# Final RMSNorm of the last output half in the second FFN stage: ones-matrix PSUM sums and a wide reciprocal square root in place of the diagonal broadcast

A Trainium2 kernel in Tile, reviewed for correctness before it was run.

## The reference

~~~python
import math
import jax, jax.numpy as jnp
from jax import lax
import numpy as np
D_MODEL = 1024
BATCH = 1
SEQ = 1024
DEPTH = 1
GRID_W = 64
CTX_LEN = 256
N_HEADS_M = 4
D_MLSTM = 1024
HEAD_DIM_M = D_MLSTM // N_HEADS_M
MLSTM_CHUNK = 128
CONV_W = 3
N_GROUPS_S = 4
D_SGU = 1024
GROUP_DIM_S = D_SGU // N_GROUPS_S
SGU_CHUNK = 128
D_FF = 2816
N_MOD = 9
POS_BASE = 10000.0
F_BIAS_LO = 3.0
F_BIAS_HI = 6.0
EPS = 1e-6
PROJ_SIZES = (D_MLSTM, D_MLSTM, D_MLSTM, 4 * N_HEADS_M, D_MLSTM, D_SGU, D_SGU, D_MODEL, D_MODEL)
N_STATE_PIECES = 4
D_PROJ = sum(PROJ_SIZES)
kernel_name = 'hybrid_mlstm_sgu_macaron_block'
def rmsnorm(x, g):
    x32 = x.astype(jnp.float32)
    y = x32 * lax.rsqrt(jnp.mean(x32 * x32, axis=-1, keepdims=True) + EPS)
    return (y * g.astype(jnp.float32)).astype(x.dtype)
def modulate(x, shift, scale):
    return x * (1.0 + scale[:, None, :]) + shift[:, None, :]
def ffn_sublayer(h, shift, scale, gate, g, w_in, w_out):
    hn = modulate(rmsnorm(h, g), shift, scale)
    a, b = jnp.split(hn @ w_in, 2, axis=-1)
    y = (jax.nn.silu(a) * b) @ w_out
    return h + 0.5 * gate[:, None, :] * y
def grid_pos_emb(rows):
    t = jnp.arange(rows * GRID_W)
    r = (t // GRID_W).astype(jnp.float32)
    col = (t % GRID_W).astype(jnp.float32)
    quarter = D_MODEL // 4
    freqs = jnp.exp(-math.log(POS_BASE) * jnp.arange(quarter, dtype=jnp.float32) / quarter)
    ar = r[:, None] * freqs
    ac = col[:, None] * freqs
    return jnp.concatenate([jnp.sin(ar), jnp.cos(ar), jnp.sin(ac), jnp.cos(ac)], axis=-1)
def split_cols(p, sizes):
    out = []
    off = 0
    for s in sizes:
        out.append(p[..., off:off + s])
        off += s
    return out
def project(h, shift, scale, g, w_in, sizes):
    hn = modulate(rmsnorm(h, g), shift, scale)
    return split_cols(hn @ w_in[:, :sum(sizes)], sizes)
def short_conv(x, w, b):
    pad = CONV_W // 2
    s = x.shape[1]
    xp = jnp.pad(x, ((0, 0), (pad, pad), (0, 0)))
    return sum(xp[:, j:j + s] * w[j] for j in range(CONV_W)) + b
def to_heads(t):
    b, s, _ = t.shape
    return t.reshape(b, s, N_HEADS_M, HEAD_DIM_M).transpose(0, 2, 1, 3).astype(jnp.float32)
def mlstm_prep(q, k, v, gates, conv_w, conv_b, b_gates):
    qk = jax.nn.silu(short_conv(jnp.concatenate([q, k], axis=-1), conv_w, conv_b))
    q, k = jnp.split(qk, 2, axis=-1)
    q = to_heads(q) * HEAD_DIM_M ** -0.5
    k = to_heads(k)
    v = to_heads(v)
    gt = jnp.moveaxis((gates + b_gates).astype(jnp.float32), -1, 1)
    nh = N_HEADS_M
    fwd = (gt[:, :nh], jax.nn.log_sigmoid(gt[:, nh:2 * nh]))
    bwd = (gt[:, 2 * nh:3 * nh], jax.nn.log_sigmoid(gt[:, 3 * nh:]))
    return q, k, v, fwd, bwd
def zero_state(bsz):
    return (jnp.zeros((bsz, N_HEADS_M, HEAD_DIM_M, HEAD_DIM_M), jnp.float32),
            jnp.zeros((bsz, N_HEADS_M, HEAD_DIM_M), jnp.float32),
            jnp.zeros((bsz, N_HEADS_M), jnp.float32))
def mlstm_scan(q, k, v, li, lf, state, reverse, emit):
    if reverse:
        q, k, v = jnp.flip(q, 2), jnp.flip(k, 2), jnp.flip(v, 2)
        li, lf = jnp.flip(li, 2), jnp.flip(lf, 2)
    bsz, nh, s, dh = q.shape
    nc = s // MLSTM_CHUNK
    def to_chunks(t):
        return jnp.moveaxis(t.reshape(t.shape[:2] + (nc, MLSTM_CHUNK) + t.shape[3:]), 2, 0)
    tri = jnp.tril(jnp.ones((MLSTM_CHUNK, MLSTM_CHUNK), dtype=bool))
    def body(carry, xs):
        c_st, n_st, m_st = carry
        qc, kc, vc, lic, lfc = xs
        b = jnp.cumsum(lfc, axis=-1)
        g = b[..., -1]
        w = g[..., None] - b + lic
        m_new = jnp.maximum(g + m_st, jnp.max(w, axis=-1))
        ws = jnp.exp(w - m_new[..., None])
        decay = jnp.exp(g + m_st - m_new)
        c_new = decay[..., None, None] * c_st + jnp.einsum('bhsv,bhsk->bhvk', vc * ws[..., None], kc)
        n_new = decay[..., None] * n_st + jnp.einsum('bhs,bhsk->bhk', ws, kc)
        if not emit:
            return (c_new, n_new, m_new), None
        dm = b[..., :, None] - b[..., None, :] + lic[..., None, :]
        dm = jnp.where(tri, dm, -jnp.inf)
        a = b + m_st[..., None]
        m_t = jnp.maximum(a, jnp.max(dm, axis=-1))
        s_ts = jnp.einsum('bhtk,bhsk->bhts', qc, kc) * jnp.exp(dm - m_t[..., None])
        inter = jnp.exp(a - m_t)
        num = jnp.einsum('bhts,bhsv->bhtv', s_ts, vc) + inter[..., None] * jnp.einsum('bhvk,bhtk->bhtv', c_st, qc)
        den = jnp.sum(s_ts, axis=-1) + inter * jnp.einsum('bhk,bhtk->bht', n_st, qc)
        h = num / jnp.maximum(jnp.abs(den), jnp.exp(-m_t))[..., None]
        return (c_new, n_new, m_new), h
    state, hs = lax.scan(body, state, (to_chunks(q), to_chunks(k), to_chunks(v), to_chunks(li), to_chunks(lf)))
    if not emit:
        return None, state
    h = jnp.moveaxis(hs, 0, 2).reshape(bsz, nh, s, dh)
    if reverse:
        h = jnp.flip(h, 2)
    return h, state
def head_layernorm(h, g):
    mu = jnp.mean(h, axis=-1, keepdims=True)
    hc = h - mu
    y = hc * lax.rsqrt(jnp.mean(hc * hc, axis=-1, keepdims=True) + EPS)
    bsz, nh, s, dh = h.shape
    return y.transpose(0, 2, 1, 3).reshape(bsz, s, nh * dh) * g.astype(jnp.float32)
def spatial_gating(u, v, g, w_s, b_s):
    bsz, s, _ = v.shape
    nc = s // SGU_CHUNK
    vn = rmsnorm(v, g).reshape(bsz, nc, SGU_CHUNK, N_GROUPS_S, GROUP_DIM_S)
    mixed = jnp.einsum('gts,bnsgc->bntgc', w_s, vn) + jnp.swapaxes(b_s, 0, 1)[:, :, None]
    return u * mixed.reshape(bsz, s, D_SGU)
def merge_branches(pieces, h_m, g_head, g_sgu, w_s, b_s, w_a, w_b, w_o):
    o, u, vs, ga, gb = pieces
    y_a = jax.nn.sigmoid(o) * head_layernorm(h_m, g_head).astype(o.dtype)
    y_b = spatial_gating(jax.nn.gelu(u), jax.nn.gelu(vs), g_sgu, w_s, b_s)
    mixed = jax.nn.sigmoid(ga) * (y_a @ w_a) + jax.nn.sigmoid(gb) * (y_b @ w_b)
    return mixed @ w_o
def setup_inputs(seed: int = 0) -> dict:
    key = jax.random.key(seed)
    ks = jax.random.split(key, 28)
    f32 = jnp.float32
    L = DEPTH
    def nrm(k, shape, s):
        return jax.random.normal(k, shape, f32) * s
    def gain(k, shape):
        return 1.0 + 0.05 * jax.random.normal(k, shape, f32)
    i_bias = nrm(ks[10], (L, 2, N_HEADS_M), 0.1)
    f_bias = jnp.linspace(F_BIAS_LO, F_BIAS_HI, N_HEADS_M, dtype=f32) + nrm(ks[11], (L, 2, N_HEADS_M), 0.1)
    return {
        'x': nrm(ks[0], (BATCH, SEQ, D_MODEL), 1.0),
        'c': nrm(ks[1], (BATCH, D_MODEL), 1.0),
        'ctx': nrm(ks[2], (BATCH, CTX_LEN, D_MODEL), 1.0),
        'c_ctx': nrm(ks[3], (D_MODEL,), 1.0),
        'w_ada': nrm(ks[4], (L, D_MODEL, N_MOD * D_MODEL), 0.5 * D_MODEL ** -0.5),
        'b_ada': nrm(ks[5], (L, N_MOD * D_MODEL), 0.01),
        'g_ffn1': gain(ks[6], (L, D_MODEL)),
        'w_ffn1_in': nrm(ks[7], (L, D_MODEL, 2 * D_FF), D_MODEL ** -0.5),
        'w_ffn1_out': nrm(ks[8], (L, D_FF, D_MODEL), D_FF ** -0.5),
        'g_mix': gain(ks[9], (L, D_MODEL)),
        'w_in': nrm(ks[12], (L, D_MODEL, D_PROJ), D_MODEL ** -0.5),
        'b_gates': jnp.stack([i_bias, f_bias], axis=2).reshape(L, 4 * N_HEADS_M),
        'conv_qk_w': nrm(ks[13], (L, CONV_W, 2 * D_MLSTM), CONV_W ** -0.5),
        'conv_qk_b': nrm(ks[14], (L, 2 * D_MLSTM), 0.01),
        'g_head': gain(ks[15], (L, D_MLSTM)),
        'g_sgu': gain(ks[16], (L, D_SGU)),
        'w_s': nrm(ks[17], (L, N_GROUPS_S, SGU_CHUNK, SGU_CHUNK), SGU_CHUNK ** -0.5),
        'b_s': 1.0 + nrm(ks[18], (L, N_GROUPS_S, SGU_CHUNK), 0.1),
        'w_branch_a': nrm(ks[19], (L, D_MLSTM, D_MODEL), D_MLSTM ** -0.5),
        'w_branch_b': nrm(ks[20], (L, D_SGU, D_MODEL), D_SGU ** -0.5),
        'w_out': nrm(ks[21], (L, D_MODEL, D_MODEL), D_MODEL ** -0.5),
        'g_ffn2': gain(ks[22], (L, D_MODEL)),
        'w_ffn2_in': nrm(ks[23], (L, D_MODEL, 2 * D_FF), D_MODEL ** -0.5),
        'w_ffn2_out': nrm(ks[24], (L, D_FF, D_MODEL), D_FF ** -0.5),
        'g_final': gain(ks[25], (D_MODEL,)),
    }
def reference(x, c, ctx, c_ctx, w_ada, b_ada, g_ffn1, w_ffn1_in, w_ffn1_out, g_mix, w_in, b_gates,
              conv_qk_w, conv_qk_b, g_head, g_sgu, w_s, b_s, w_branch_a, w_branch_b, w_out,
              g_ffn2, w_ffn2_in, w_ffn2_out, g_final):
    rows = x.shape[1] // GRID_W
    bsz = x.shape[0]
    h = x + grid_pos_emb(rows).astype(x.dtype)[None]
    hc = ctx
    for layer in range(DEPTH):
        is_last = layer == DEPTH - 1
        mods = jnp.split(jax.nn.silu(c) @ w_ada[layer] + b_ada[layer], N_MOD, axis=-1)
        mods_c = jnp.split(jax.nn.silu(c_ctx)[None] @ w_ada[layer] + b_ada[layer], N_MOD, axis=-1)
        h = ffn_sublayer(h, mods[0], mods[1], mods[2], g_ffn1[layer], w_ffn1_in[layer], w_ffn1_out[layer])
        hc = ffn_sublayer(hc, mods_c[0], mods_c[1], mods_c[2], g_ffn1[layer], w_ffn1_in[layer], w_ffn1_out[layer])
        p_lat = project(h, mods[3], mods[4], g_mix[layer], w_in[layer], PROJ_SIZES)
        ctx_sizes = PROJ_SIZES[:N_STATE_PIECES] if is_last else PROJ_SIZES
        p_ctx = project(hc, mods_c[3], mods_c[4], g_mix[layer], w_in[layer], ctx_sizes)
        q_l, k_l, v_l, gf_l, gb_l = mlstm_prep(*p_lat[:N_STATE_PIECES], conv_qk_w[layer], conv_qk_b[layer], b_gates[layer])
        q_c, k_c, v_c, gf_c, gb_c = mlstm_prep(*p_ctx[:N_STATE_PIECES], conv_qk_w[layer], conv_qk_b[layer], b_gates[layer])
        state0 = zero_state(bsz)
        hcf, st_f = mlstm_scan(q_c, k_c, v_c, gf_c[0], gf_c[1], state0, False, not is_last)
        hcb, st_b = mlstm_scan(q_c, k_c, v_c, gb_c[0], gb_c[1], state0, True, not is_last)
        hlf, _ = mlstm_scan(q_l, k_l, v_l, gf_l[0], gf_l[1], st_f, False, True)
        hlb, _ = mlstm_scan(q_l, k_l, v_l, gb_l[0], gb_l[1], st_b, True, True)
        y_lat = merge_branches(p_lat[N_STATE_PIECES:], hlf + hlb, g_head[layer], g_sgu[layer], w_s[layer], b_s[layer],
                               w_branch_a[layer], w_branch_b[layer], w_out[layer])
        h = h + mods[5][:, None, :] * y_lat
        if not is_last:
            y_ctx = merge_branches(p_ctx[N_STATE_PIECES:], hcf + hcb, g_head[layer], g_sgu[layer], w_s[layer], b_s[layer],
                                   w_branch_a[layer], w_branch_b[layer], w_out[layer])
            hc = hc + mods_c[5][:, None, :] * y_ctx
            hc = ffn_sublayer(hc, mods_c[6], mods_c[7], mods_c[8], g_ffn2[layer], w_ffn2_in[layer], w_ffn2_out[layer])
        h = ffn_sublayer(h, mods[6], mods[7], mods[8], g_ffn2[layer], w_ffn2_in[layer], w_ffn2_out[layer])
    return rmsnorm(h, g_final)
_drawn_inputs = setup_inputs
def setup_inputs(seed=0):
    import zlib
    import numpy as np
    out = dict(_drawn_inputs(seed))
    spreads = {}
    factors = {'ctx': 8.0,
     'c_ctx': 6.7,
     'b_ada': 7.727,
     'g_ffn1': 8.0,
     'g_mix': 5.962,
     'conv_qk_w': 63.08,
     'conv_qk_b': 64.0,
     'g_head': 64.0,
     'g_sgu': 8.0,
     'b_s': 6.049,
     'g_ffn2': 8.0}
    for name, (base, spread) in spreads.items():
        noise = np.random.default_rng([zlib.crc32(name.encode()), seed]).standard_normal(out[name].shape)
        drawn = base * np.exp(spread * noise) if base else spread * noise
        out[name] = __import__('jax').numpy.asarray(drawn.astype(out[name].dtype))
    for name, factor in factors.items():
        out[name] = (out[name] * factor).astype(out[name].dtype)
    return out
~~~

## The kernel before

This version passed the check below.

Parts that the change does not touch are left out, as marked.

~~~python
from collections import deque
from contextlib import ExitStack
import numpy as np
import concourse.bass as bass
import concourse.tile as tile
from concourse import mybir
F32 = mybir.dt.float32
F32R = mybir.dt.float32r
I32 = mybir.dt.int32
AF = mybir.ActivationFunctionType
ALU = mybir.AluOpType
PSUM = bass.MemoryType.PSUM
DRAM = bass.MemoryType.DRAM
D = 1024
SEQ = 1024
CTX = 256
DFF = 2816
NH = 4
HD = 256
NKT = D // 128
NF = DFF // 128
EPS = 1e-6
BIG = 1e30
NFP = NF // 2
VEC = {}
# ... lines 26 to 32 left out
NVEC = _o
COST = lambda f: getattr(f, 'cost', 512)
MODG = lambda d: d % 2 == 0
RSEQ = (1, 2, 7, 4, 6, 5, 3)
# ... lines 37 to 41 left out
def _build(ctx, tc, nc, a, out):
    V, S, G, T = nc.vector, nc.scalar, nc.gpsimd, nc.tensor
    def pool(name, **kw):
        return ctx.enter_context(tc.tile_pool(name=name, bufs=1, reuse_waits="tile", **kw))
# ... lines 46 to 50 left out
    hsp = dr.tile([2, NKT, 128, 512], F32, name="hsp")
    ybsp, yasp, osp, gasp, gbsp, mbsp = (dr.tile([2, NKT, 128, 512], F32, name=n)
                                         for n in ("ybsp", "yasp", "osp", "gasp", "gbsp", "mbsp"))
    ksp, qsp, vsp, vnsp = (dr.tile([8, 128, 1024], F32, name=n) for n in ("ksp", "qsp", "vsp", "vnsp"))
    kcsp = dr.tile([8, 128, 256], F32, name="kcsp")
    vcsp = dr.tile([2, 128, 1024], F32, name="vcsp")
    scr = dr.tile([2, 64, 2, 128], F32, name="scr")
    srow = dr.tile([2, NH, 2, 8, 128], F32, name="srow")
    vec = cp.tile([128, NVEC], F32, name="vec")
    nc.sync.dma_start(vec, a["vec"])
    cst = cp.tile([128, 5, 128], F32, name="cst")
# ... lines 62 to 64 left out
    ones = cp.tile([128, 128], F32, name="ones")
    G.memset(ones, 1.0)
    onesr = cp.tile([128, 128], F32R, name="onesr")
    V.tensor_copy(onesr, ones)
    epst = cp.tile([128, 1], F32, name="epst")
    G.memset(epst, EPS)
    def vc(name, i):
        o = VEC[name][0] + i
# ... lines 73 to 76 left out
    def t2(name, dt=F32, shape=(128, 512)):
        return tp.tile(list(shape), dt, name=name, tag="t2", bufs=12)
    def mm_ps(name):
        return ps.tile([128, 512], F32, name=name, tag="mm", bufs=4)
    def sm_ps(name):
        return ps.tile([128, 512], F32, name=name, tag="sm", bufs=4)
    class Weights:
        def __init__(self, order, name):
            self.c = ExitStack()
            self.pool = self.c.enter_context(tc.tile_pool(name=name, bufs=1, reuse_waits="tile"))
# ... lines 87 to 90 left out
        def load(self):
            n, i, w = self.order.popleft()
            src = a[n][i]
            if self.n % 4 < 2:
                raw = self.pool.tile([128, w], F32, name="raw", tag="raw", bufs=2)
            else:
                raw = hnp.tile([128, w], F32, name="raw", tag="pg0" if self.n == 2 else "pg1", bufs=8)
            self.n += 1
            nc.sync.dma_start(raw, src)
            hl = self.pool.tile([128, 2, w], F32R, name="hl", tag="hl", bufs=3)
            last = split(hl, raw)
            self.ready.append((n, i, hl))
            self.held += 1
            return last
        def take(self, n, i):
            if not self.ready:
# ... lines 107 to 130 left out
    def mm3(pt, terms, first=True):
        n = len(terms) * 3
        i = 0
        for lh, ll, rh, rl in terms:
            for x, y in ((lh, rh), (lh, rl), (ll, rh)):
                T.matmul(pt, x, y, start=first and i == 0, stop=i == n - 1, skip_group_check=True)
                i += 1
            pump(rh.shape[-1])
# ... lines 139 to 142 left out
    def hnpage(tb, name):
        return hnp.tile([128, 2, 512], F32R, name=name, tag=f"pg{tb}", bufs=8)
    class Norm:
        act = False
        def __init__(self, h, nt, eng, alt=1):
            self.h, self.nt, self.eng, self.alt = h, nt, eng, alt
        def sq(self, d, first=None):
            nt = self.nt
            if d == 0 if first is None else first:
                self.acc = t2("acc")
                S.activation(self.acc[:, :nt], self.h[d], AF.Square)
            else:
                sq = t2("sq")
                S.activation(sq[:, :nt], self.h[d], AF.Square)
                (self.eng if d % self.alt == 0 else V).tensor_tensor(self.acc[:, :nt], self.acc[:, :nt], sq[:, :nt], ALU.add)
        def sums(self, nj):
            p4 = sm_ps("p4")
            for j in range(nj):
                T.matmul(p4[:, j:j + 1], self.acc[:, j * 128:(j + 1) * 128], ones[:, 0:1], start=True, stop=True)
            return p4
        def rstd(self):
            nj = self.nt // 128
            p4 = self.sums(nj)
            y = rsqrt(p4[:, :nj], nj, 1.0 / D, self.act)
            self.diag = [t2("diag", F32R) for _ in range(2)]
            for j in range(nj):
                hi, lo = (t[:, j * 128:(j + 1) * 128] for t in self.diag)
                S.activation(hi, ident, AF.Copy, scale=y[:, j:j + 1])
                V.scalar_tensor_tensor(lo, ident, y[:, j:j + 1], hi.bitcast(F32), ALU.mult, ALU.subtract)
        def bcast(self):
            rb = sm_ps("rb")
            for i, t in enumerate(self.diag):
                T.matmul(rb[:, :self.nt], onesr, t[:, :self.nt], start=i == 0, stop=i == 1)
            self.rb = rb[:, :self.nt]
        def stat(self):
            for d in range(NKT):
                self.sq(d)
            self.rstd()
            self.bcast()
        def mod(self, d, sc, sh, hi, lo):
            t = t2("nt")[:, :self.nt]
            V.scalar_tensor_tensor(t, self.h[d], sc[:, d:d + 1], self.rb, ALU.mult, ALU.mult)
            if MODG(d):
                S.activation(t, t, AF.Identity, bias=sh[:, d:d + 1])
# ... lines 187 to 189 left out
                S.activation(hi, t, AF.Identity, bias=sh[:, d:d + 1])
                V.scalar_tensor_tensor(lo, t, sh[:, d:d + 1], hi.bitcast(F32), ALU.add, ALU.subtract)
        def queue(self, sc, sh, pages, off=0, gap=(6, 4, 0), cost=512):
            todo.extend([nop] * gap[0] + [self.rstd] + [nop] * gap[1] + [self.bcast] + [nop] * gap[2])
            for d in range(NKT):
                def f(d=d):
                    pg = pages[d]
                    self.mod(d, sc, sh, pg[:, 0, off:off + self.nt], pg[:, 1, off:off + self.nt])
                f.cost = cost
                todo.append(f)
        def inplace(self, d, sc, sh):
            t = self.h[d]
            V.scalar_tensor_tensor(t, t, sc[:, d:d + 1], self.rb, ALU.mult, ALU.mult)
            S.activation(t, t, AF.Identity, bias=sh[:, d:d + 1])
    class Tail(Norm):
        act = True
        def __init__(self, h, acc, nt):
            super().__init__(h, nt, V)
            self.p4 = sm_ps("p4")
            for j in range(nt // 128):
                T.matmul(self.p4[:, j:j + 1], acc[:, j * 128:(j + 1) * 128], ones[:, 0:1], start=j == 0, stop=False,
                         skip_group_check=True)
        def sq(self, d, last):
            sq = t2("sq")
            S.activation(sq[:, :self.nt], self.h[d], AF.Square)
            for j in range(self.nt // 128):
                T.matmul(self.p4[:, j:j + 1], sq[:, j * 128:(j + 1) * 128], ones[:, 0:1], start=False, stop=last,
                         skip_group_check=True)
        def sums(self, nj):
            return self.p4
    class Factors:
        def __init__(self, lo, hi):
            self.lo, self.hi = lo, hi
            self.pages = {}
        def put(self, alloc, p, k, src):
            pg = alloc(p)
            split(pg, src)
            self.pages.setdefault(p, {})[k] = pg
        def ready(self, p):
            return len(self.pages.get(p, ())) == 4
        def early(self, alloc, p, k):
            self.put(alloc, p, k, self.lo[k if p == 1 else k + 4])
        def late(self, alloc, half, pairs=False):
            x1, x2, y1, y2 = self.lo[:4], self.lo[4:], self.hi[:4], self.hi[4:]
            def sub(eng, dst, a_, b_):
                return lambda: eng.tensor_tensor(dst, a_, b_, ALU.subtract)
            def put(p, k, src):
                return lambda: self.put(alloc, p, k, src)
            res = []
            for k in range(4):
                res += half(k) + [sub(V, x1[k], y1[k], x1[k]), put(5, k, x1[k])]
            for k in range(4):
                res += half(k + 4) + [sub(V, x1[k], y2[k], x1[k]), put(6, k, x1[k])]
            for k in range(4):
                res += [sub(V, y1[k], y2[k], y1[k]), put(7, k, y1[k])]
            if pairs:
                for k in (1, 2, 3, 0):
                    res += [sub(V, x2[k], x2[k], x1[k]), put(4, k, x2[k]), put(3, k, y2[k])]
                return res
            for k in range(4):
                res += [sub(V, x2[k], x2[k], x1[k]), put(4, k, x2[k])]
            res += [put(3, k, y2[k]) for k in range(4)]
            return res
    SEQ = (1, 6, 5, 2, 7, 4, 3)
    HSEQ = (1, 2, 5, 6, 7, 4, 3)
    class Gate:
        def __init__(self, name, raw, ring, depth, sums, pairs, head):
            self.name, self.raw, self.ring, self.depth, self.sums, self.pairs = name, raw, ring, depth, sums, pairs
            fs = [f for kp in range(pairs) for f in (kp, kp + pairs)]
# ... lines 259 to 290 left out
        def load(self):
# ... lines 292 to 307 left out
            split(hl, src)
            self.ready.append((key, hl))
            self.held += 1
            if p == 3:
                del self.s[f]
        def prod(self, pt, f, p, pages, first):
# ... lines 314 to 316 left out
            for k in range(4):
                sl = slice(k * 128, (k + 1) * 128)
                for x, y in ((0, 0), (0, 1), (1, 0)):
                    T.matmul(pt, hl[:, x, sl], pages[p][k][:, y, :], start=first and i == 0, stop=i == 11,
                             skip_group_check=not first)
                    i += 1
                pump(512)
        def step(self, f, p, pages, store):
# ... lines 325 to 327 left out
            if first:
                u[bank] = mm_ps("qa") if bank == "A" else sm_ps("qb")
            pt = u[bank]
            self.prod(pt, f, p, pages, first)
# ... lines 332 to 356 left out
        def out(self, f, lo, hi, store):
# ... lines 358 to 368 left out
            for fn in (st(2, lo), sub(lo1, hi1, lo1), sub(hi1, hi, hi1), st(7, hi1), sub(mid, hi, lo1), st(3, hi),
                       st(5, lo1), sub(lo, lo, mid), st(4, lo), st(6, mid)):
                fn.cost = 1152
                todo.append(fn)
    OSEQ = (1, 2, 4, 7, 6, 5, 3)
    class Out:
        def __init__(self, name, raw, fsp, hlsp, graw, wring, gring, depth):
            self.name, self.raw, self.fsp, self.hlsp = name, raw, fsp, hlsp
            self.graw, self.wring, self.gring, self.depth = graw, wring, gring, depth
# ... lines 378 to 388 left out
        def load(self):
# ... lines 390 to 415 left out
            self.ready.append((p, kp, w, g))
        def run(self, post, post3, last, tick, halves=1):
            for p in OSEQ:
                grp = p not in (2, 3)
                adbank[0] = mm_ps if p == 6 else sm_ps
                if grp:
                    pts = [(sm_ps if p in (4, 6) else mm_ps)("po") for _ in range(4)]
                def tile_(pt, kp, m, w, g, cs=slice(0, 512)):
                    sl = slice(m * 128, (m + 1) * 128)
                    for i, (x, y) in enumerate(((0, 0), (0, 1), (1, 0))):
# ... lines 426 to 437 left out
                for hx in range(halves if p == 3 else 0):
                    cs = slice(hx * 512 // halves, (hx + 1) * 512 // halves)
                    for m, pt in enumerate(pts):
                        for p_, kp_, w, g in list(self.ready)[:group]:
                            assert p_ == p
                            tile_(pt, kp_, m, w, g, cs)
                        post3(m, pt, hx, cs)
                if p != 3:
                    post(p, pts)
            last()
    HLP = (3, 5, 6)
    HEAD = 3
    warm = cp.tile([128, 1], F32, name="warm")
    fx = pool("fx", side="right")
    def fxpage(name, dt=F32R, shape=(128, 2, 512)):
        return fx.tile(list(shape), dt, name=name, tag="fx", bufs=12)
# ... lines 454 to 458 left out
    def xpage(tag, name, shape=(128, 1024), dt=F32):
        if not xps:
            xps.append(pool("x"))
        return xps[0].tile(list(shape), dt, name=name, tag=tag, bufs=4)
    def rawpg(name="rawq"):
# ... lines 464 to 466 left out
    class Stage:
        def __init__(self, nm, w_in, ring2):
            self.nm, self.ring2, self.rg, self.n = nm, ring2, None, 0
            self.c, self.ch = ExitStack(), ExitStack()
            hp = self.ch.enter_context(tc.tile_pool(name="h" + nm, bufs=1, side="right", reuse_waits="tile"))
            self.h = [[hp.tile([128, 512], F32, name="h", tag="h", bufs=16) for _ in range(NKT)] for _ in range(2)]
# ... lines 473 to 487 left out
        def rpage(self, name, shape=(128, 2, 512), dt=F32R):
            return self.rg.tile(list(shape), dt, name=name, tag="ring2", bufs=self.ring2)
# ... lines 490 to 495 left out
        def store(self, p, kp, t):
            if p in HLP:
                pg = self.rg.tile([128, 2, 512], F32R, name="fhl", tag="sums_h", bufs=2)
# ... lines 499 to 502 left out
        def gate(self, items, tick=None):
            self.fsp = {p: dr.tile([NFP, 128, 512], F32, name=f"fsp{self.nm}{p}") for p in SEQ if p not in HLP}
            self.hlsp = {p: dr.tile([NFP, 128, 2, 512], F32, name=f"fsp{self.nm}{p}") for p in HLP}
# ... lines 506 to 509 left out
            for n, (f, p) in enumerate(q.steps):
                while not F.ready(p):
                    todo.popleft()()
                if p == 3 and self.rg is None:
                    self.ch.close()
                    self.rg = self.c.enter_context(tc.tile_pool(name="rg" + self.nm, bufs=1, side="right", reuse_waits="tile"))
                    self.n = 0
                    q.depth = 4 + self.ring2
                    q.sums = lambda n: self.rg.tile([128, 512], F32, name=n, tag="sums", bufs=2)
                    q.mid = lambda: self.rg.tile([128, 512], F32, name="ft", tag="ft", bufs=1)
# ... lines 520 to 523 left out
        def rawpage(self, f):
            if f < 4 or 12 <= f < 16:
                return hnp.tile([128, 1024], F32, name="rw", tag="pg0", bufs=8)
            if f < 12:
                return hnp.tile([128, 1024], F32, name="rw", tag="pg1", bufs=8)
            return fxpage("rw", F32, (128, 1024))
        def outp(self, name, graw, gring, gate, nlo, lo_rows, final, keep, tick=None, halves=1, first=None, base=None):
# ... lines 531 to 533 left out
            h3 = [self.rg.tile([128, 1024], F32, name="h3", tag="sums_h", bufs=2) if d % 4 == 0 else
                  fxpage("h3", F32, (128, 1024)) for d in range(NKT)]
            hv = [[h3[d][:, tb * 512:(tb + 1) * 512] for d in range(NKT)] for tb in range(2)]
            nj = [Norm(hv[tb], 512, V) for tb in range(2)]
            for n_ in nj:
                n_.act = True
            X, Y = [None] * 4, [None] * 4
            def acc(tb, d, src, sq=None):
                V.scalar_tensor_tensor(hv[tb][d], src, gate[:, d:d + 1], hv[tb][d], ALU.mult, ALU.add)
                if sq is not None:
                    nj[tb].sq(d, sq)
                    keep(tb, d, hv[tb][d])
            def later(fs, cost):
                for f in fs:
                    f.cost = cost
                    todo.append(f)
            def post(p, pts):
                ms = list(enumerate(pts))
                if p == 1:
# ... lines 553 to 555 left out
                    if base is not None:
                        for tb, d in [(0, d) for d in range(NKT)] + [(1, d) for d in range(NKT)]:
                            load, add = base(hv, tb, d)
                            later([load], 0)
                            later([add], 1024)
                elif p == 2:
                    def res(tb, d):
                        return lambda: nc.sync.dma_start(hv[tb][d], hsp[tb, d])
                    if base is None:
                        later([res(0, d) for d in range(4)], 512)
                    for m, pt in ms:
                        if base is None:
                            later([res(0, m + 4), res(1, m), res(1, m + 4)], 512)
                        later([lambda m=m, pt=pt: acc(0, m, pt)], 2048)
                elif p == 4:
                    later([lambda m=m, pt=pt: acc(0, m + 4, pt) for m, pt in ms], 2048)
                elif p == 7:
                    for m, pt in ms:
                        Y[m] = t2("py")
                        S.copy(Y[m], pt)
                elif p == 6:
                    S.activation(warm, epst, AF.Sqrt)
                    later([lambda m=m, pt=pt: V.tensor_add(X[m], X[m], pt) for m, pt in ms], 1024)
                    later([lambda m=m: V.tensor_add(Y[m], Y[m], X[m]) for m in range(4)], 1024)
                    for m in range(4):
                        later([lambda m=m: acc(0, m + 4, Y[m]), lambda m=m: nj[0].sq(m + 4, m == 0),
                               lambda m=m: keep(0, m + 4, hv[0][m + 4])], 768)
                    for m in range(4):
                        later([lambda m=m: acc(1, m, X[m]), lambda m=m: nj[0].sq(m, False),
                               lambda m=m: keep(0, m, hv[0][m])], 768)
                elif p == 5:
                    flush()
                    for m, pt in ms:
                        V.tensor_add(Y[m], Y[m], pt)
                    todo.extend([nop, nj[0].rstd])
                    for m in range(4):
                        later([lambda m=m: acc(1, m + 4, Y[m], m == 0)], 2048 // halves)
                    todo.append(lambda: nlo(nj[0]))
                    later([lambda d=d: lo_rows(nj[0], d) for d in range(NKT)], 1536 // halves)
            nh = []
            def post3(m, pt, hx, cs):
                if m == 0 and hx == 0:
                    flush()
                if halves == 1:
                    acc(1, m, pt, False)
                    return
                if m == 0:
                    nh.append(Tail([h_[:, cs] for h_ in hv[1]], nj[1].acc[:, cs], 512 // halves))
                    first(nh[-1])
                n_ = nh[-1]
                V.scalar_tensor_tensor(n_.h[m], pt[:, cs], gate[:, m:m + 1], n_.h[m], ALU.mult, ALU.add)
                n_.sq(m, m == 3)
                if m == 3:
                    final(n_, cs)
            o.run(post, post3, (lambda: final(nj[1])) if halves == 1 else nop, tick, halves)
    def rsqrt(src, n, scale, act=False):
        x = cp.tile([128, 8], F32, name="rs_x", tag="rs_x", bufs=2)[:, :n]
        y = cp.tile([128, 8], F32, name="rs_y", tag="rs_y", bufs=2)[:, :n]
        z = cp.tile([128, 8], F32, name="rs_z", tag="rs_z", bufs=2)[:, :n]
        V.tensor_scalar(x, src, scale, EPS, ALU.mult, ALU.add)
        if act:
            S.activation(z, x, AF.Sqrt)
            V.reciprocal(y, z)
        else:
            V.tensor_scalar(y.bitcast(I32), x.bitcast(I32), -0.5, 1597463007.0, ALU.mult, ALU.add)
        for _ in range(1 if act else 3):
            V.scalar_tensor_tensor(z, y, -0.5, y, ALU.mult, ALU.mult)
            V.tensor_mul(z, z, x)
            V.scalar_tensor_tensor(y, z, 1.5, y, ALU.add, ALU.mult)
        return y
    sc2 = cp.tile([128, 2, 8], F32, name="sc2")
    S.activation(sc2[:, 0, :], vs_("c"), AF.Silu)
    S.activation(sc2[:, 1, :], vs_("c_ctx"), AF.Silu)
    mods = cp.tile([128, 9, 2, 8], F32, name="mods")
    cp.tile([128, 32], F32, name="pad")
    def ada_load(page, m, hf, k):
        pgt = page()
        o = m * 1024 + hf * 512
        nc.sync.dma_start(pgt, a["w_ada"][k, :, o:o + 512])
        return pgt
    def ada_acc(eng, acc, pgt, q, k, first):
        if eng is G:
            G.tensor_scalar(acc if first else pgt, pgt, sc2[:, q, k:k + 1], 0.0, ALU.mult, ALU.add)
            if not first:
                G.tensor_tensor(acc, acc, pgt, ALU.add)
        elif first:
            eng.tensor_scalar(acc, pgt, sc2[:, q, k:k + 1], 0.0, ALU.mult, ALU.add)
        else:
            eng.scalar_tensor_tensor(acc, pgt, sc2[:, q, k:k + 1], acc, ALU.mult, ALU.add)
    def ada_red(acc, red, hf):
        tr = t2("adtr")
        V.transpose(tr, acc)
        V.tensor_reduce(red[:, hf * 16:(hf + 1) * 16], tr.rearrange("p (b r) -> p b r", r=32),
                        mybir.AxisListType.X, ALU.add)
# ... lines 650 to 657 left out
    def ada_steps(page, accp, m, conds):
        reds = [cp.tile([128, 32], F32, name="adred", tag="adred", bufs=2) for _ in conds]
        for hf in range(2):
            accs = [accp.tile([128, 512], F32, name="adacc", tag=f"adacc{i}", bufs=1) for i in range(len(conds))]
# ... lines 662 to 669 left out
            if len(conds) == 2:
                for acc, red in zip(accs, reds):
                    ada_red(acc, red, hf)
                    yield
            else:
# ... lines 675 to 680 left out
    NQ = 4
    QW = 1024 // NQ
    QD = QW // 128
    KP = 512 // QW
    def ada_page(qt, kp, tag):
        pg = hnp.tile([128, KP, 2, QW], F32, name="adapg", tag=tag, bufs=8)
# ... lines 687 to 690 left out
    def ada_rows(pr, pgs, kp):
        for i, pg in enumerate(pgs):
            k = kp * KP + i
            T.matmul(pr[0:2, 0:2 * QW], sc2[:, :, k], pg, start=k == 0, stop=k == NKT - 1, skip_group_check=True)
    def ada_copy(pr):
        row = t2("adrow", shape=(2, 2 * QW))
        S.copy(row, pr[0:2, 0:2 * QW])
        return row
    def ada_flip(pc, row):
        for j in range(2 * QD):
            T.matmul(pc[:, 2 * j:2 * j + 2], row[:, j * 128:(j + 1) * 128], ident[0:2, 0:2], start=True, stop=True,
                     skip_group_check=True)
    def ada_side(qt, reds):
        bv = vs_("b_ada").rearrange("p (m d) -> p m d", m=9)
        cs = slice(qt * QD, (qt + 1) * QD)
        p8 = sm_ps("p8")
        for q, red in enumerate(reds):
            T.matmul(p8[:, q * 16:q * 16 + 16], grp4, red[:, 0:16], start=True, stop=True)
        for q in (1, 0):
            for r in range(4):
                sl = slice(32 * r, 32 * r + 32)
                V.tensor_add(mods[sl, 0:2, q, cs],
                             p8[sl, q * 16:q * 16 + 16].rearrange("p (m d r) -> p m d r", m=2, r=4)[:, :, :, r], bv[sl, 0:2, cs])
            scale_mod(0, 1, q, "g_ffn1", cs)
    def ada_done(qt, pc):
        sl = slice(qt * QD, (qt + 1) * QD)
# ... lines 717 to 722 left out
    smod = cp.tile([128, 3, 2, 8], F32, name="smod")
    def scale_mod(i, m, q, g, sl=slice(0, 8)):
        return V.scalar_tensor_tensor(smod[:, i, q, sl], mods[:, m, q, sl], 1.0, vs_(g)[:, sl], ALU.add, ALU.mult)
    hgate = cp.tile([128, 2, 2, 8], F32, name="hgate")
# ... lines 727 to 730 left out
    gcsp = dr.tile([NFP, 2, 128, 2, 256], F32, name="gcsp")
    W = Weights([("w1i", f, 1024) for f in range(2 * NF)], "w1")
    A = Stage("1", "w1i", 3)
# ... lines 734 to 740 left out
    def add_pos(tb, d, h=h, pos=pos):
        hv = h[tb][d].rearrange("p (r c) -> p r c", c=64)
        if d < 4:
            pv = pos[:, d * 16 + tb * 8:d * 16 + tb * 8 + 8].unsqueeze(2).to_broadcast([128, 8, 64])
        else:
            o = 64 + (d - 4) * 64
            pv = pos[:, o:o + 64].unsqueeze(1).to_broadcast([128, 8, 64])
        V.tensor_tensor(hv, hv, pv, ALU.add)
    junk = mm_ps("junk")
    def idle(n):
        for _ in range(n):
            T.matmul(junk[:, 0:128], ones, ones, start=True, stop=True)
    hncp = [fxpage("hnc", F32R, (128, 2, 2, 256)) for _ in range(4)]
    hnc = [hncp[d // 2][:, d % 2] for d in range(NKT)]
    nct = Norm(hc, 256, V)
    def mod0(*ds):
        ts = [t2("nt")[:, 0:256] for _ in ds]
        for d, t in zip(ds, ts):
            S.activation(t, hc[d], AF.Identity, bias=mods[:, 0, 1, d:d + 1], scale=smod[:, 0, 1, d:d + 1])
# ... lines 760 to 762 left out
    def scaled0():
        for d in range(NKT):
            V.tensor_tensor(hc[d], hc[d], nct.rb, ALU.mult)
    order = ctx.enter_context(ExitStack())
    order.enter_context(tc.manual_schedule(engines={mybir.EngineType.PE, mybir.EngineType.DVE, mybir.EngineType.Activation}))
# ... lines 768 to 803 left out
    reds = [cp.tile([128, 32], F32, name="adred", tag="adred", bufs=2) for _ in range(2)]
# ... lines 805 to 878 left out
    def adapg1():
        return A.rg.tile([128, 512], F32, name="adapg", tag="adapg", bufs=2)
    class Rg:
        def tile(self, *args, **kw):
            return A.rg.tile(*args, **kw)
# ... lines 884 to 896 left out
    FM = Factors(None, None)
# ... lines 898 to 912 left out
    def wsplit(f):
        g = A.rg.tile([128, 2, 256], F32R, name="gc", tag=("sums", "adapg")[f % 2], bufs=2)
# ... lines 915 to 934 left out
    pos2 = A.rg.tile([128, 512], F32, name="ft", tag="ft", bufs=1)[:, 0:320]
    nc.sync.dma_start(pos2, a["pos"])
    def base(hv, tb, d):
        return (lambda: nc.sync.dma_start(hv[tb][d], a["xT"][d, :, tb * 512:(tb + 1) * 512]),
                lambda: add_pos(tb, d, hv, pos2))
# ... lines 940 to 972 left out
    def flex(name):
# ... lines 974 to 976 left out
        flexes.append((es, es.enter_context(tc.tile_pool(name=name, bufs=1, side="right", reuse_waits="tile"))))
    def fl(tag, name, shape, dt, bufs):
        return flexes[-1][1].tile(list(shape), dt, name=name, tag=tag, bufs=bufs)
# ... lines 980 to 983 left out
    class Stream:
        def __init__(self):
            self.q, self.ready, self.extra, self.n = deque(), deque(), 0, 0
        def ring(self):
# ... lines 988 to 1023 left out
    THREE = ((0, 0), (0, 1), (1, 0))
    class Rows:
        def __init__(self, name, emit, early):
            self.name, self.emit = name, emit
            self.r = {}
# ... lines 1029 to 1089 left out
    class Pair:
        def __init__(self, name, i, emit, ctx_emit=None):
            self.name, self.i, self.emit, self.ctx_emit = name, i, emit, ctx_emit
        def load(self, p):
# ... lines 1094 to 1106 left out
        def prod(self, p, hl):
# ... lines 1108 to 1155 left out
            elif p == 3:
                emit(self.i, 0, 1, self.u, pt)
    def rows_steps(name, emit, side=(), early=False):
        r = Rows(name, emit, early)
        n = 0
# ... lines 1161 to 1265 left out
    GN = gpg[:, 0:160].rearrange("p (i c) -> p i c", i=10)
# ... lines 1267 to 1295 left out
    COL = colpg[:, 0:384].rearrange("p (a b) -> p a b", a=3)
    decB = colpg[:, 384:512]
    def gate_math():
# ... lines 1299 to 1323 left out
        R = t2("R", shape=(128, 2, 128))
        V.tensor_copy(R, rp[:, 0:256].rearrange("p (a b) -> p a b", a=2))
        Q = raw2("Q")[:, 0:640].rearrange("p (a b) -> p a b", a=5)
# ... lines 1327 to 1337 left out
        GR = t2("GR", shape=(1, 256))
# ... lines 1339 to 1386 left out
        CB = t2("CB", shape=(128, 320))
# ... lines 1388 to 1403 left out
        RB = t2("RB", shape=(64, 2, 128))
# ... lines 1405 to 1419 left out
    csp = dr.tile([NH, 2, 128, 514], F32, name="csp")
# ... lines 1421 to 1441 left out
    def contexts():
        kv = ctx_load(0)
        yield
        for h_ in range(NH):
            kc, vc_ = kv
            C = [fl("C", "C", (128, 2, 257), F32, 2) for _ in range(2)]
# ... lines 1448 to 1584 left out
    BOTH = (0, 1)
    AHEAD = [(0, 0, BOTH), (1, 0, BOTH), (0, 1, BOTH), (1, 1, BOTH)] + [(dt, kh, BOTH) for dt in range(2, NKT) for kh in range(2)]
# ... lines 1587 to 1599 left out
    class Head:
        def __init__(self, h_):
            self.h = h_
            self.P, self.iB = {}, {}
# ... lines 1604 to 1660 left out
        def loop(self, hook):
# ... lines 1662 to 1665 left out
            for t in range(8):
                for d in range(2):
# ... lines 1668 to 1671 left out
                    for c_ in range(2):
                        G.tensor_tensor(qi[:, c_, :], self.qT[c_][:, n * 128:(n + 1) * 128],
                                        self.iB[d, hf][:, nn * 128:(nn + 1) * 128], ALU.mult)
                    pn = sm_ps("pn")
                    vsl = self.v1[hf][:, nn, :]
                    T.matmul(pn[:, 0:257], self.P[d, hf][:, nn * 128:(nn + 1) * 128], vsl, start=True, stop=False)
                    for c_ in range(2):
                        T.matmul(pn[:, 0:257], qi[:, c_, :], self.C[d][:, c_, :], start=False, stop=c_ == 1)
                    dn = fl("dn", "dn", (128, 1), F32, 4)
                    V.tensor_scalar(dn, pn[:, 256:257], COL[:, 1, r:r + 1], None, ALU.max)
                    V.tensor_scalar(dn, pn[:, 256:257], -1.0, dn, ALU.mult, ALU.max)
                    V.reciprocal(dn, dn)
                    hmv = hm[hf][:, nn, :]
                    if n not in done:
# ... lines 1686 to 1695 left out
        def finish(self, put):
            rs = rsqrt(self.mv[:, :, 1], 8, 1.0)
            for n in range(8):
                hv = self.hm[n // 4][:, n % 4, :]
                V.tensor_scalar(hv, hv, self.mv[:, n, 0:1], rs[:, n:n + 1], ALU.subtract, ALU.mult)
            for c_ in range(2):
                ct = 2 * self.h + c_
                for hf in range(2):
                    sg = t2("sg")
                    nc.sync.dma_start(sg, osp[hf, ct])
                    pt = sm_ps("pth")
                    for nn in range(4):
                        T.transpose(pt[:, nn * 128:(nn + 1) * 128], self.hm[hf][:, nn, c_ * 128:(c_ + 1) * 128], ident)
# ... lines 1709 to 1738 left out
    FILL = ((4, 6), (0, 2, 4, 6, 7), (0, 2, 4, 6), (0, 1, 2))
    for h_ in range(NH):
        hd = heads[h_]
        lds = {}
        def hook(t):
# ... lines 1744 to 1749 left out
            if h_ + 1 < NH:
                if t == 1:
                    heads.append(Head(h_ + 1))
                    heads[-1].kq()
                    heads[-1].begin()
# ... lines 1755 to 1775 left out
    B = Stage("2", "w2i", 5)
# ... lines 1777 to 1788 left out
    B.head()
    n3 = [Norm(h2[tb], 512, V) for tb in range(2)]
    for n_ in n3:
        n_.act = True
    S.activation(warm, epst, AF.Sqrt)
    def fin_o(dt, tb, pt):
        if tb == 1:
            B.preload()
        hv = h2[tb][dt]
        V.scalar_tensor_tensor(hv, pt, mods[:, 5, 0, dt:dt + 1], hv, ALU.mult, ALU.add)
        n3[tb].sq(dt)
        nc.sync.dma_start(hsp[tb, dt], hv)
    for tb in range(2):
        tiles("w_o", [(dt, kh, (tb,)) for dt in range(NKT) for kh in range(2)], mixp, fin_o)
    for tb in range(2):
        st.run(2 * NKT)
        if tb == 0:
            todo.extend([nop] * 4 + [n3[0].rstd] + [nop] * 4 + [n3[0].bcast])
            for p in (1, 2):
                for k in range(4):
                    todo.append(lambda k=k, p=p: n3[0].inplace(k if p == 1 else k + 4, m7, m6))
                    todo.append(lambda k=k, p=p: B.F.early(fpage, p, k))
    flush()
    n1_ = n3[1]
    B.gate([n1_.rstd] + [nop] * 5 + [n1_.bcast] + B.F.late(fpage, lambda k: [lambda: n1_.inplace(k, m7, m6)]))
    def put(n_, tb, d, pool_, cs=slice(0, 512), hold=None):
        o_ = n_.h[d]
        if pool_:
            G.tensor_tensor(o_, o_, n_.rs, ALU.mult)
        else:
            V.scalar_tensor_tensor(o_, o_, vc("g_final", d), n_.rb, ALU.mult, ALU.mult)
        q = nc.scalar if pool_ and cs.stop == 512 else nc.sync
        st_ = (q, out[d, :, tb * 512 + cs.start:tb * 512 + cs.stop], o_)
        if hold is None:
            q.dma_start(*st_[1:])
            return
        hold.append(st_)
        while hold and (len(hold) > 2 or d == NKT - 1):
            q, dst, src = hold.pop(0)
            q.dma_start(dst, src)
    kept = []
    def bc(n_):
        n_.bcast()
        n_.rs = t2("rbs")[:, :n_.nt]
        S.copy(n_.rs, n_.rb)
    def fin2(n_, cs):
        n_.rstd()
        bc(n_)
        for d in (5, 4, 6, 0, 7, 1, 2, 3):
            put(n_, 1, d, d > 4, cs)
    def scaled(n_):
        for d in (5, 6, 7):
            S.activation(n_.h[d], n_.h[d], AF.Copy, scale=vc("g_final", d))
    B.outp("w2o", lambda: xpage("raw", "graw", (128, 512)), lambda: B.rpage("gring"), hgate[:, 1, 0, :],
           lambda n_: n_.bcast(), lambda n_, d: put(n_, 0, d, False, hold=kept), fin2, lambda tb, d, t: None, halves=2, first=scaled)
def _tiles(w):
    k, n = w.shape
    return np.ascontiguousarray(w.reshape(k // 128, 128, n // 128, 128).transpose(2, 1, 0, 3)).reshape(n // 128, 128, k)
def _cols(v):
    return np.ascontiguousarray(v.reshape(-1, 128).T)
def layout(x, c, ctx, c_ctx, w_ada, b_ada, g_ffn1, w_ffn1_in, w_ffn1_out, g_mix, w_in, b_gates,
           conv_qk_w, conv_qk_b, g_head, g_sgu, w_s, b_s, w_branch_a, w_branch_b, w_out,
           g_ffn2, w_ffn2_in, w_ffn2_out, g_final):
    f = np.float32
    def A(v):
        return np.asarray(v)
    x, c, ctx, c_ctx = A(x)[0], A(c)[0], A(ctx)[0], A(c_ctx)
    win = A(w_in)[0]
    off = {}
    o = 0
    for n, w in (("q", 1024), ("k", 1024), ("v", 1024), ("g", 16), ("o", 1024), ("u", 1024), ("vs", 1024), ("ga", 1024), ("gb", 1024)):
        off[n] = win[:, o:o + w]
        o += w
    r = {}
    r["xT"] = np.ascontiguousarray(x.T).reshape(8, 128, 1024)
    r["cT"] = np.ascontiguousarray(ctx.T).reshape(8, 128, 256)
    parts = {
        "b_ada": _cols(A(b_ada)[0]), "g_ffn1": _cols(A(g_ffn1)[0]), "g_mix": _cols(A(g_mix)[0]),
# ... lines 1867 to 1907 left out
def kernel(**inputs):
    import concourse.bacc as bacc
    from concourse.bass_utils import run_bass_kernel_spmd
    arrs = layout(**inputs)
    nc = bacc.Bacc("TRN2", target_bir_lowering=False, num_devices=1)
    arrays, args = {}, {}
    for name, v in arrs.items():
        arrays[f"in_{name}_dram"] = v
        args[name] = nc.dram_tensor(f"in_{name}_dram", v.shape, mybir.dt.from_np(v.dtype), kind="ExternalInput").ap()
    out = nc.dram_tensor("out_0_dram", (8, 128, 1024), F32, kind="ExternalOutput").ap()
# ... lines 1918 to 1923 left out
~~~

## The change

The tail of the kernel waits on the last half-block's norm: column sums, a small rsqrt, two diagonal tiles, a broadcast matmul and a copy. The new `Wide` class multiplies the squares by a full 128x128 matrix of ones, so the sum of squares arrives in PSUM already broadcast over all partitions. `inverse` then computes the reciprocal root on a [128, 256] tile with a Sqrt activation, a reciprocal and one Newton step, and its result serves both the Vector and the GpSimd puts. Three filler matmuls into unused columns of the same tile keep TensorE busy while ScalarE computes the last square.

~~~diff
--- before.py
+++ after.py
@@ -216,8 +216,28 @@
                 T.matmul(self.p4[:, j:j + 1], sq[:, j * 128:(j + 1) * 128], ones[:, 0:1], start=False, stop=last,
                          skip_group_check=True)
         def sums(self, nj):
             return self.p4
+    class Wide(Norm):
+        def __init__(self, h, acc, nt):
+            super().__init__(h, nt, V)
+            self.p4 = sm_ps("p4")
+            T.matmul(self.p4[:, :nt], ones, acc, start=True, stop=False, skip_group_check=True)
+        def sq(self, d, last):
+            sq = t2("sq")
+            S.activation(sq[:, :self.nt], self.h[d], AF.Square)
+            for _ in range(3 if last else 0):
+                T.matmul(self.p4[:, 384:512], ones, ones, start=True, stop=True, skip_group_check=True)
+            T.matmul(self.p4[:, :self.nt], ones, sq[:, :self.nt], start=False, stop=last, skip_group_check=True)
+        def inverse(self):
+            x, z, y = (t2(n)[:, :self.nt] for n in ("rwx", "rwz", "rwy"))
+            V.tensor_scalar(x, self.p4[:, :self.nt], 1.0 / D, EPS, ALU.mult, ALU.add)
+            S.activation(z, x, AF.Sqrt)
+            V.reciprocal(y, z)
+            V.scalar_tensor_tensor(z, y, -0.5, y, ALU.mult, ALU.mult)
+            V.tensor_mul(z, z, x)
+            self.rs = self.rb = t2("rbs")[:, :self.nt]
+            V.scalar_tensor_tensor(self.rs, z, 1.5, y, ALU.add, ALU.mult)
     class Factors:
         def __init__(self, lo, hi):
             self.lo, self.hi = lo, hi
             self.pages = {}
@@ -599,9 +619,9 @@
                 if halves == 1:
                     acc(1, m, pt, False)
                     return
                 if m == 0:
-                    nh.append(Tail([h_[:, cs] for h_ in hv[1]], nj[1].acc[:, cs], 512 // halves))
+                    nh.append((Wide if hx else Tail)([h_[:, cs] for h_ in hv[1]], nj[1].acc[:, cs], 512 // halves))
                     first(nh[-1])
                 n_ = nh[-1]
                 V.scalar_tensor_tensor(n_.h[m], pt[:, cs], gate[:, m:m + 1], n_.h[m], ALU.mult, ALU.add)
                 n_.sq(m, m == 3)
@@ -1831,10 +1851,13 @@
         n_.bcast()
         n_.rs = t2("rbs")[:, :n_.nt]
         S.copy(n_.rs, n_.rb)
     def fin2(n_, cs):
-        n_.rstd()
-        bc(n_)
+        if cs.start:
+            n_.inverse()
+        else:
+            n_.rstd()
+            bc(n_)
         for d in (5, 4, 6, 0, 7, 1, 2, 3):
             put(n_, 1, d, d > 4, cs)
     def scaled(n_):
         for d in (5, 6, 7):
~~~

## The check

The check is the build for the chip, then a run in the instruction-level simulator with its race detector on. The run must end, and the outputs must be finite and agree with the reference within bounds. The ways it can end:

A. it passes
B. a data race: two accesses to the same memory (SBUF, PSUM or DRAM) that nothing orders, a PSUM bank conflict among them
C. a semaphore race: a wait that different increments can meet, or an increment or clear that is not ordered with a wait and can change what the wait sees
D. deadlock or hang: instructions wait on each other for ever, whether the build finds the cycle, the simulator stops, or the run times out
E. NaN or inf turns up in an output or on the way
F. wrong values: finite, but they differ from the reference by more than the check allows
G. a read of memory that was never written or still holds another tile's data, or an access out of bounds
H. the build refuses the kernel: no space, an operand or instruction that the hardware rules do not allow, or a check of the builder such as low-precision accumulation
I. the chip stops the program with an error

## The review, before the run

**PSUM accumulation in `Wide` (least trusted).** With `halves=2`, `nt` is 256 and `p4` is one [128, 512] fp32 tile, which is exactly one 2 KiB bank. The PE order for the second half is as follows.

1. The constructor issues `T.matmul(self.p4[:, :nt], ones, acc, start=True, stop=False, ...)`. This clears the bank's written-bits, writes columns 0:256 with the sums for d = 4..7 and sets their bits.
2. `sq(0)`, `sq(1)` and `sq(2)` each issue one matmul with `start=False`, which adds to columns 0:256.
3. `sq(3, True)` first issues three of `T.matmul(self.p4[:, 384:512], ones, ones, start=True, stop=True, ...)`.
4. It then issues the last matmul on `[:, :nt]` with `start=False`.

The fillers write disjoint columns, but they lie in the same bank and in all four quadrants. The Trainium skill's page on PSUM says that a starting matmul clears the bits of the whole 2 KiB bank in the quadrants it writes, whichever columns it addresses. The data stays. A following matmul without start overwrites wherever the bit is clear.

Step 3 therefore clears the bits of columns 0:256, and step 4 overwrites the running sum. What remains is the sum of squares of block d = 3 alone, one of the eight 128-row blocks.

**Does the simulator follow this?** The passing `Tail` code says so. It uses `start=j == 0` for column 0 and no start for column 1, in a rotating `sm` bank that earlier full-width tiles have used. Column 1 is correct only if the start on column 0 cleared the bits of the whole bank. `skip_group_check=True` on every matmul in `Wide` removes the check that might have objected.

**Size of the error.** `inverse` multiplies by `1.0 / D` with D = 1024, but only 128 rows contribute. With similar energy per block, the mean square is about 1/8 of the true one, so `rs` is about sqrt(8) = 2.83 times too large. It also varies per token with block 3's share. The affected columns are 256:512 of `tb` = 1, that is tokens 768 to 1023, a quarter of the output. Everything stays finite because block 3's sum is positive and EPS is added.

**Order on PE.** The fillers cannot usefully move past the last accumulation. The code emits them first, and same-bank accesses to one tile are ordered in any case.

**First half.** `(Wide if hx else Tail)` keeps `Tail` for hx = 0, and `if cs.start:` picks `inverse` only for hx = 1. The two choices agree.

**Broadcast layout.** `ones` is [128, 128] and symmetric, so every output partition holds the column's total. No diagonal or transpose is needed. The 256 output columns fit one bank.

**Arithmetic of `inverse`.** With y near 1/sqrt(x), z = -0.5·y², then z·x, then (z + 1.5)·y. This is the same Newton step as `rsqrt` with `act=True`.

**Operands.** Each Vector instruction takes at most one PSUM input: `tensor_scalar` reads `p4`, and the rest are SBUF. `self.rs = self.rb` is an SBUF tile, so the GpSimd multiply in `put` is legal.

**Slots.** `Wide` needs one `sm` bank and no `rb` bank, one fewer than before. `inverse` takes four of the twelve `t2` slots, three of them short-lived. The old path took two diagonals and `rbs`. No cycle over slots appears.

**Races.** Squares on ScalarE feed PE, PE feeds Vector through `p4`, and `rs` feeds Vector and GpSimd. All are Tile-tracked tiles. The fillers read only the constant `ones`.

**Uninitialised reads.** Columns 0:256 are fully written before `inverse` reads them, and columns 384:512 are never read.

**Scaled blocks.** `first(nh[-1])` rescales d = 5, 6, 7 only after their squares are in `nj[1].acc`, as before.

Chances: A 4%, B 1%, C 0.5%, D 1.5%, E 1%, F 90%, G 1%, H 1%, I 0%.

Forecast: F.

## The result

The version gave wrong values.

~~~text
output 0 (1, 1024, 1024): relative error 9.235e-01 (under 2e-2 is asked for); farthest at (0, 778, 802): 23.50327491760254 for 7.306671142578125
~~~

## The repair

A later version passed the same check. Against the failing version:

~~~diff
--- before.py
+++ after.py
@@ -219,20 +219,22 @@
             return self.p4
     class Wide(Norm):
         def __init__(self, h, acc, nt):
             super().__init__(h, nt, V)
             self.p4 = sm_ps("p4")
             T.matmul(self.p4[:, :nt], ones, acc, start=True, stop=False, skip_group_check=True)
         def sq(self, d, last):
             sq = t2("sq")
             S.activation(sq[:, :self.nt], self.h[d], AF.Square)
-            for _ in range(3 if last else 0):
-                T.matmul(self.p4[:, 384:512], ones, ones, start=True, stop=True, skip_group_check=True)
+            if last:
+                junk = mm_ps("junk")
+                for _ in range(3):
+                    T.matmul(junk[:, 0:128], ones, ones, start=True, stop=True)
             T.matmul(self.p4[:, :self.nt], ones, sq[:, :self.nt], start=False, stop=last, skip_group_check=True)
         def inverse(self):
             x, z, y = (t2(n)[:, :self.nt] for n in ("rwx", "rwz", "rwy"))
             V.tensor_scalar(x, self.p4[:, :self.nt], 1.0 / D, EPS, ALU.mult, ALU.add)
             S.activation(z, x, AF.Sqrt)
             V.reciprocal(y, z)
             V.scalar_tensor_tensor(z, y, -0.5, y, ALU.mult, ALU.mult)
             V.tensor_mul(z, z, x)
             self.rs = self.rb = t2("rbs")[:, :self.nt]
~~~

## Why

The fault is in `Wide.sq`, in the pair `for _ in range(3 if last else 0):` and `T.matmul(self.p4[:, 384:512], ones, ones, start=True, stop=True, skip_group_check=True)`. These fillers write the same PSUM tile that holds an unfinished accumulation. `sm_ps` allocates [128, 512] fp32, which is one 2 KiB bank, so columns 384:512 share a bank with columns 0:256. The fillers also cover all 128 partitions, hence all four quadrants.

On TensorE the order for the second half (hx = 1, `nt` = 256) is as follows.

1. The constructor's matmul with `start=True` puts the column sums of the squares for d = 4..7 into columns 0:256.
2. `sq(0)`, `sq(1)` and `sq(2)` add to those columns with `start=False`.
3. `sq(3, True)` issues three fillers with `start=True`. The first of them already clears the written-bits of the whole bank. The data in columns 0:256 stays.
4. The last matmul, `start=False`, finds the bits of columns 0:256 clear and overwrites the partial sum with block 3's sum alone.

`inverse` then scales this by `1.0 / D` with D = 1024, although only 128 rows contributed. If block 3 carries one eighth of a token's energy, `rs` is sqrt(8) = 2.83 times too large.

The message fits. `cs.start` is 256 for hx = 1, so the affected tokens are 512 + 256 = 768 to 1023, and the farthest point is at token 778. There 23.503 / 7.307 = 3.217, whose square is 10.35. That means block 3 held about 1/10.35 of that token's energy, a plausible draw around 1/8. If the relative error is a ratio of norms, a quarter of the tokens off by a factor 2.83 gives 1.83 · sqrt(1/4) = 0.91, against 0.9235 reported.

In the repair, `junk = mm_ps("junk")` together with `T.matmul(junk[:, 0:128], ones, ones, start=True, stop=True)` removes the fault. The fillers now clear the bits of a different bank, one that Tile gave to `junk`, so the group in `p4` stays whole until its last matmul. This is a cure: the four accumulating matmuls after the first now all find their bits set.

Dropping `skip_group_check=True` from the fillers is not what corrects the values; each filler was a start-and-stop matmul before too, and what is new is the separate tile. The `if last:` in place of `range(3 if last else 0)` only restructures the loop. `inverse`, the constructor and the choice between `Wide` and `Tail` are unchanged, and the repaired version passed with them, so none of them was at fault.

The evidence does not print the error per token or the contents of `p4`. It also does not say whether the group check would have refused the original fillers without `skip_group_check=True`; that is not run.

## On a chip

Yes, a chip should give the same wrong values with no error raised: the Trainium skill's page on PSUM reports, as measured on trn2, that a starting matmul clears the written-bits of the whole bank in the quadrants it writes, and that an interrupted group then overwrites its partial sum. No chip run of this kernel is shown.

## The review in hindsight

The review was right, and the deciding step was listing TensorE's order and applying the bank-wide clear to the fillers: "Step 3 therefore clears the bits of columns 0:256, and step 4 overwrites the running sum." It did not stop at the disjoint columns.

It also looked for evidence that the simulator follows the rule, in the passing `Tail` code with `start=j == 0`, instead of assuming it. Its prediction of tokens 768 to 1023 and a factor near 2.83 agrees with the farthest point at token 778 and the ratio 3.217. One sentence goes a little far: the passing `Tail` can show that the clear reaches column 1, beside the column addressed, but not that it reaches the whole bank. The forecast did not suffer from it.

## What to carry to other kernels

When filler or warm-up matmuls are added beside an open accumulation, compare banks and quadrants, not columns: a `start=True` matmul clears the written-bits of the whole bank in the quadrants it writes, so the next accumulating matmul of another group open there overwrites its partial sum. Give such matmuls a PSUM tile in another bank, as the repair does. Where `skip_group_check=True` stands on the matmuls of a group, trace by hand every start that falls between its first and last matmul.
